# A change to a kernel

A Trainium2 kernel in Tile for eight cores. Each change is traced through the code before it is run; then its result is given, and at the end why.

## The inputs

From the reference program:

~~~python
D_MODEL = 1024
BATCH = 1
SEQ = 1024
DEPTH = 1
GRID_W = 64
Q_BLOCK = 128
ROPE_THETA = 10000.0
EPS = 1e-6
MLA_HEADS = 8
MLA_NOPE_DIM = 64
MLA_ROPE_DIM = 32
MLA_V_DIM = 64
Q_LORA_RANK = 256
KV_LORA_RANK = 128
GQA_HEADS = 8
GQA_KV_HEADS = 2
GQA_HEAD_DIM = 64
IN_COLS = (Q_LORA_RANK, KV_LORA_RANK, MLA_ROPE_DIM,
           GQA_HEADS * GQA_HEAD_DIM, GQA_KV_HEADS * GQA_HEAD_DIM, GQA_KV_HEADS * GQA_HEAD_DIM)
D_IN = sum(IN_COLS)
MLA_OUT = MLA_HEADS * MLA_V_DIM
GQA_OUT = GQA_HEADS * GQA_HEAD_DIM
D_MIX = MLA_OUT + GQA_OUT
D_FF = 2816
N_MOD = 9
kernel_name = "hybrid_mla_gqa_macaron_adaln_encoder"
_drawn_inputs = setup_float32
def setup_float32(seed: int = 0) -> dict:
    key = jax.random.key(0)
    ks = jax.random.split(key, 24)
    D, L = D_MODEL, DEPTH
    def w(k, shape, fan_in, mult=1.0):
        return jax.random.normal(k, shape, jnp.float32) * (fan_in ** -0.5) * mult
    def gain(k, shape):
        return 1.0 + 0.02 * jax.random.normal(k, shape, jnp.float32)
    return {
        "x": jax.random.normal(ks[0], (BATCH, SEQ, D), jnp.float32),
        "c": jax.random.normal(ks[1], (BATCH, D), jnp.float32),
        "w_ada": w(ks[2], (L, D, N_MOD * D), D, 0.5),
        "b_ada": 0.02 * jax.random.normal(ks[3], (L, N_MOD * D), jnp.float32),
        "g_ffn1": gain(ks[4], (L, D)),
        "w1_gu": w(ks[5], (L, D, 2 * D_FF), D),
        "w1_down": w(ks[6], (L, D_FF, D), D_FF),
        "g_mix": gain(ks[7], (L, D)),
        "w_in": w(ks[8], (L, D, D_IN), D),
        "g_q_lat": gain(ks[9], (L, Q_LORA_RANK)),
        "w_uq": w(ks[10], (L, Q_LORA_RANK, MLA_HEADS * (MLA_NOPE_DIM + MLA_ROPE_DIM)), Q_LORA_RANK),
        "g_kv_lat": gain(ks[11], (L, KV_LORA_RANK)),
        "w_ukv": w(ks[12], (L, KV_LORA_RANK, MLA_HEADS * (MLA_NOPE_DIM + MLA_V_DIM)), KV_LORA_RANK),
        "g_qhead": gain(ks[13], (L, GQA_HEAD_DIM)),
        "g_khead": gain(ks[14], (L, GQA_HEAD_DIM)),
        "g_out_mla": gain(ks[15], (L, MLA_OUT)),
        "g_out_gqa": gain(ks[16], (L, GQA_OUT)),
        "w_out": w(ks[17], (L, D_MIX, D), D_MIX),
        "g_ffn2": gain(ks[18], (L, D)),
        "w2_gu": w(ks[19], (L, D, 2 * D_FF), D),
        "w2_down": w(ks[20], (L, D_FF, D), D_FF),
        "g_final": gain(ks[21], (D,)),
    }
def setup_float32(seed=0):
    import zlib
    import numpy as np
    out = dict(_drawn_inputs(seed))
    spreads = {}
    factors = {'g_ffn1': 8.0,
     'g_mix': 8.0,
     'g_q_lat': 8.0,
     'g_kv_lat': 8.0,
     'g_qhead': 8.0,
     'g_khead': 8.0,
     'g_out_mla': 64.0,
     'g_out_gqa': 64.0,
     'g_ffn2': 22.379,
     'g_final': 7.561}
    for name, (base, spread) in spreads.items():
        noise = np.random.default_rng([zlib.crc32(name.encode()), seed]).standard_normal(out[name].shape)
        drawn = base * np.exp(spread * noise) if base else spread * noise
        out[name] = __import__('jax').numpy.asarray(drawn.astype(out[name].dtype))
    for name, factor in factors.items():
        out[name] = (out[name] * factor).astype(out[name].dtype)
    return out
def setup_inputs():
    return {k: jnp.asarray(v).astype(jnp.bfloat16) for k, v in setup_float32(0).items()}
~~~

## The kernel

This version passes the check below. Parts that the changes do not touch are left out, as marked.

~~~python
import numpy as np
import ml_dtypes
import concourse.bass as bass
import concourse.tile as tile
from concourse import mybir
from concourse.libnrt import PhysicalAddress, logical_to_physical_core_id, get_dma_mask_from_physical
BF = mybir.dt.bfloat16
F32 = mybir.dt.float32
HF = mybir.dt.float16
I32 = mybir.dt.int32
AF = mybir.ActivationFunctionType
ALU = mybir.AluOpType
# ... lines 13 to 42 left out
def kernel(tc, ins, outs):
    nc = tc.nc
    V, S, G, PE = nc.vector, nc.scalar, nc.gpsimd, nc.tensor
# ... lines 46 to 48 left out
    root = ExitStack()
    with root:
        root.enter_context(tc.manual_schedule(engines={POOL, mybir.EngineType.SP}))
        def pool(name, bufs=1, **kw):
            return root.enter_context(tc.sbuf_pool(name=name, bufs=bufs, **kw))
        per = pool("per")
        ring = pool("ring", bufs=11)
        def wtile(name):
            return ring.tile([128, 4096], BF, name=name, tag="w")
        ident = per.tile([128, 128], BF, name="ident")
        identh = per.tile([128, 128], HF, name="identh")
        identf = per.tile([128, 128], F32, name="identf")
        onesh = per.tile([128, 128], HF, name="onesh")
        onesb = per.tile([128, 1], BF, name="onesb")
        rows2 = per.tile([32, 128], BF, name="rows2")
        rows = per.tile([128, 128], BF, name="rows")
        vecT = per.tile([128, 107], F32, name="vecT")
        modT = per.tile([128, 72], F32, name="modT")
        gt1 = per.tile([128, 8], F32, name="gt1")
        gt2 = per.tile([128, 8], F32, name="gt2")
        Am = per.tile([128, 8], F32, name="Am")
        A2 = per.tile([128, 8], F32, name="A2")
        A1 = per.tile([128, 8], F32, name="A1")
        qgT = [per.tile([128, 4, 128], HF, name=f"qgT{q}") for q in range(2)]
        qmT = [per.tile([128, 4, 128], HF, name=f"qmT{q}") for q in range(2)]
        rope = per.tile([128, 192], F32, name="rope")
        gq = per.tile([128, 64], BF, name="gq")
        gk = per.tile([128, 64], BF, name="gk")
# ... lines 77 to 84 stand in the diff
        wsrc = per.tile([128, 512], BF, name="wsrc")
        w_uq = per.tile([128, 2, 768], BF, name="w_uq")
        w_uk = per.tile([128, 8, 128], BF, name="w_uk")
        w_ukv = per.tile([128, 8, 2, 64], BF, name="w_ukv")
        kT_m = per.tile([128, 8, 8, 128], HF, name="kT_m")
        v_m = per.tile([128, 8, 8, 65], BF, name="v_m")
        kT_g = per.tile([128, 8, 2, 128], HF, name="kT_g")
        v_g = per.tile([128, 8, 2, 65], BF, name="v_g")
        mg1 = per.tile([128, 8, 16], F32, name="mg1")
        mg2 = per.tile([128, 8, 24], F32, name="mg2")
        mg3 = per.tile([128, 8, 32], F32, name="mg3")
        small = pool("small", bufs=2)
        tmp = pool("tmp", bufs=3)
        sq = pool("sq", bufs=4)
        hneg = per.tile([128, 8], F32, name="hneg")
# ... lines 100 to 114 stand in the diff
        early = early_cm.__enter__()
        cT = early.tile([128, 1], BF, name="cT")
        xT = early.tile([128, 8, 128], BF, name="xT")
        yrecv = early.tile([128, 8, 128], HF, name="yrecv")
        xp = early.tile([128, 1024], BF, name="xp")
        xo = early.tile([128, 1024], BF, name="xo")
        V.memset(wsrc[:], 0.0)
        warm_act = small.tile([128, 1], F32, name="warm_act")
        S.dma_start(out=cT[:], in_=ins["c"][0, :].unsqueeze(1))
        S.activation(warm_act[:], wsrc[:, 0:1], AF.Tanh)
        nc.sync.dma_start(out=wada[:, 0:2048], in_=ins["w_ada"][0, :, 0:2048])
        pid = nc.sync.partition_id()
        par = pid % 2
        nc.sync.dma_start(out=xo[:], in_=ins["x"][0, bass.ds(par * 128, 128), :])
        nc.sync.dma_start(out=xp[:], in_=ins["x"][0, bass.ds((1 - par) * 128, 128), :])
        def load_rows(eng, t, lo, n, ap):
            eng.dma_start(out=t[lo:lo + n, :], in_=ap.rearrange("(r p) -> r p", p=128))
        G.dma_start(out=ident[:], in_=ident_d[:, :])
        load_rows(G, rows, 0, 72, ins["b_ada"][0, :])
        load_rows(G, rows, 72, 8, ins["g_ffn1"][0, :])
# ... lines 135 to 137 left out
        def load_w1(lst, nm, base, i, gate=False):
            t = wtile(f"w1{nm}{i}")[:].rearrange("p (k f) -> p k f", k=8)[:, :, :g1w[i]]
            if gate:
                G.memset(t[0:1, 0, 0:1], 0.0)
            nc.sync.dma_start(out=t, in_=ins["w1_gu"][0, :, bass.ds(par * HALF + (base + g1o[i]), g1w[i])].rearrange("(k p) f -> p k f", p=128))
            lst.append(t)
        load_w1(wa1, "a", 0, 0)
        def loads_2():
            load_w1(wb1, "b", 2816, 0, True)
            for i in range(1, 4):
                load_w1(wa1, "a", 0, i)
                load_w1(wb1, "b", 2816, i)
                if i == 1:
                    nc.sync.dma_start(out=wada[:, 2048:5120], in_=ins["w_ada"][0, :, 2048:5120])
            load_rows(nc.sync, rows2, 0, 8, ins["g_mix"][0, :])
            load_rows(nc.sync, rows2, 8, 8, ins["g_ffn2"][0, :])
            load_rows(nc.sync, rows2, 16, 4, ins["g_out_mla"][0, :])
            load_rows(nc.sync, rows2, 20, 4, ins["g_out_gqa"][0, :])
            load_rows(nc.sync, rows2, 24, 2, ins["g_q_lat"][0, :])
            load_rows(nc.sync, rows2, 26, 1, ins["g_kv_lat"][0, :])
            for i in range(3):
                n = min(4, 11 - 4 * i)
                t = wtile(f"w1d{i}")[:].rearrange("p (k f) -> p k f", k=4)[:, :n, :]
                nc.sync.dma_start(out=t, in_=ins["w1_down"][0, i * 512:i * 512 + n * 128, :].rearrange("(k p) f -> p k f", p=128))
# ... lines 162 to 183 left out
        ps1 = ps1_cm.__enter__()
        def bank(p, dt=F32, name="bk"):
            return p.tile([128, 512] if dt == F32 else [128, 1024], dt, name=name, tag="bk")
# ... lines 187 to 195 left out
        def ada(lo, n, gath, stream, ps=None):
            ps = ps if ps is not None else bank(ps1)
# ... lines 198 to 205 left out
        def warm(n, ps=None):
            ps = ps if ps is not None else bank(ps1)
            for _ in range(n):
                PE.matmul(ps[:], lhsT=wsrc[:, 0:128], rhs=wsrc[:], start=True, stop=True)
# ... lines 210 to 252 left out
        def glu(ps, dst):
            th = tmp.tile([128, 256], F32, name="th", tag="th")
            u = tmp.tile([128, 256], F32, name="u", tag="u")
            S.activation(th[:], ps[:, 0:256], AF.Tanh, scale=0.5)
            V.scalar_tensor_tensor(u[:], th[:], 1.0, ps[:, 0:256], op0=ALU.add, op1=ALU.mult)
            V.scalar_tensor_tensor(dst, u[:], 1.0 / 32, ps[:, 256:512], op0=ALU.mult, op1=ALU.mult)
# ... lines 259 to 262 left out
        for i in range(4):
            if i == 0:
# ... lines 265 to 269 left out
                for cc_ in range(2):
                    glu(p2[cc_], act1[:, cc_, :])
                ch = 2
                continue
            for cc_ in range(3):
                ps = bank(ps1)
                up1(ps, wa1[i], 0, cc_)
                up1(ps, wb1[i], 256, cc_)
                glu(ps, act1[:, ch, :])
# ... lines 279 to 281 left out
        psv = bank(ps1, BF)
        PE.transpose(psv[:, :27], rows2[:27, :], ident[:27, :27])
        V.tensor_copy(vecT[:, 80:107], psv[:, :27])
        mods(16, 24, mg2)
        V.tensor_scalar(gt1[:], modT[:, 16:24], 8.0, None, op0=ALU.mult)
        V.scalar_tensor_tensor(Am[:], modT[:, 32:40], 1.0, vecT[:, 80:88], op0=ALU.add, op1=ALU.mult)
        shm, gtm, sh2 = modT[:, 24:32], modT[:, 40:48], modT[:, 48:56]
        for q in range(2):
            psx = bank(ps1, BF)
            for j in range(4):
                PE.transpose(psx[:, j * 128:(j + 1) * 128], xo[:, (q * 4 + j) * 128:(q * 4 + j + 1) * 128], ident[:])
            S.copy(xT[:, q * 4:q * 4 + 4, :], psx[:, :512].rearrange("p (j t) -> p j t", j=4))
        ysend = early.tile([128, 8, 128], HF, name="ysend")
        order = tc.manual_schedule(engines={mybir.EngineType.PE})
        order.__enter__()
        def down1(j, lo, ps, o, start, stop):
            for k in range(11):
                PE.matmul(ps[:, o:o + 128], lhsT=wd1[k // 4][:, k % 4, j * 128:(j + 1) * 128], rhs=act1[:, k, lo:lo + 128], start=(start and k == 0), stop=(stop and k == 10))
        for qs in ((0, 1), (2,), (3,)):
            pd = {q: bank(ps1) for q in qs}
            for ks in (range(9), (9, 10)):
                for q in qs:
                    for e in range(2):
                        for k in ks:
                            PE.matmul(pd[q][:, e * 128:e * 128 + 128], lhsT=wd1[k // 4][:, k % 4, (2 * q + e) * 128:(2 * q + e + 1) * 128], rhs=act1[:, k, 0:128],
                                      start=(e == 0 and k == 0), stop=(e == 1 and k == 10))
            for q in qs:
                (V.tensor_copy if q % 2 else S.copy)(ysend[:, 2 * q:2 * q + 2, :], pd[q][:, :256].rearrange("p (e t) -> p e t", e=2))
        with tc.collective(replica_groups=GROUPS, shared_outs=[yrecv[:]], sems=1, stream="y1") as cc:
            (s,) = cc.sems
            for arm in tc.SwitchCoreId([POOL], n=128):
                cc.remote_dma(yrecv[:], ysend[:], remote_sem=s, **_peer(arm, (arm.logical % 8) ^ 1))
            loads_3()
            cc.wait_inc(s, 16, acquire=[yrecv[:]])
# ... lines 316 to 350 stand in the diff
        def own1(j):
            b, o = slot[j]
            down1(j, 128, own[b], o, o == 0, False)
        def add1(b, js):
            n_ = 128 * len(js)
            PE.matmul(own[b][:, :n_], lhsT=identh[:], rhs=yrecv[:, js[0]:js[0] + len(js), :], start=False, stop=True)
# ... lines 357 to 362 stand in the diff
        add1(1, (2, 3))
        own1(4)
        own1(5)
        for j in range(4):
            n1.stat(j)
# ... lines 368 to 372 left out
        for j in (4, 5, 6):
            n1.stat(j)
        warm(2, wb1_)
        n1.stat(7)
        early_cm.__exit__(None, None, None)
        wa2, wb2, wd2 = [], [], []
        w2q = []
        for i in range(6):
            n = min(512, 2816 - 512 * i)
            for lst, base, nm in ((wa2, 0, "a"), (wb2, 2816, "b")):
                w2q.append((lst, f"w2{nm}{i}", n, ins["w2_gu"][0, :, base + i * 512:base + i * 512 + n].rearrange("(k p) f -> p k f", p=128)))
        def load_w2(n_tiles, gate=False):
            for _ in range(n_tiles):
                lst, nm, n, src = w2q.pop(0)
                t = wtile(nm)[:].rearrange("p (k f) -> p k f", k=8)[:, :, :n]
                if gate:
                    G.memset(t[0:1, 0, 0:1], 0.0)
                    gate = False
                nc.sync.dma_start(out=t, in_=src)
                lst.append(t)
        def loads_4():
# ... lines 394 to 400 stand in the diff
                t = wtile(f"w2d{i}")[:].rearrange("p (k f) -> p k f", k=4)[:, :n, :]
# ... lines 402 to 407 stand in the diff
        GSq = mid.tile([128, 64], HF, name="GSq")
        GCk = mid.tile([128, 64], F32, name="GCk")
        GSk = mid.tile([128, 64], F32, name="GSk")
        def halves(ap, w):
            return ap.rearrange("p (b s w) -> p b s w", b=2, s=2)
        def table(gc, gs, g):
            V.tensor_tensor(gc[:], rope[:, 0:64], g[:], op=ALU.mult)
            for s_ in range(2):
                V.tensor_tensor(halves(gs[:], 16)[:, :, s_, :], halves(rope[:, 64:128], 16)[:, :, s_, :], halves(g[:], 16)[:, :, 1 - s_, :], op=ALU.mult)
        vsg = mid.tile([128, 2, 65], BF, name="vsg")
        ksg = mid.tile([64, 2, 128], HF, name="ksg")
        vsm = mid.tile([128, 8, 65], BF, name="vsm")
        ksm = mid.tile([96, 8, 128], HF, name="ksm")
        kpe = mid.tile([128, 128], HF, name="kpe")
        mBg = mid.tile([128, 136], HF, name="mBg")
        mBm = mid.tile([128, 136], HF, name="mBm")
        qgn = mid.tile([128, 8, 64], HF, name="qgn")
        qmn = mid.tile([128, 800], HF, name="qmn")
        sj = mid.tile([128, 256], BF, name="sj")
        ada3 = []
        psa = bank(ps1)
# ... lines 429 to 435 stand in the diff
        G.memset(kpe[:], 0.0)
        G.memset(mBg[:], 0.0)
        G.memset(mBm[:], 0.0)
        G.memset(qmn[:, 768:800], 0.0)
        G.tensor_copy(w_uk[:, :, 0:64], w_ukv[:, :, 0, :])
        V.tensor_scalar(gq[:], gq[:], 0.125, None, op0=ALU.mult)
        table(GCq, GSq, gq)
        def rope_sum(E, t1, t2, src, H, D, C, Sn):
            w = D // 4
            E.tensor_tensor(t1, src, C.unsqueeze(1).to_broadcast([128, H, D]), op=ALU.mult)
            def v5(ap, s_):
                return ap.rearrange("p h (b s w) -> p h b s w", b=2, s=2)[:, :, :, s_, :]
            for s_ in range(2):
                sn = Sn.rearrange("p (b s w) -> p b s w", b=2, s=2)[:, :, s_, :].unsqueeze(1).to_broadcast([128, H, 2, w])
                E.tensor_tensor(v5(t2, s_), v5(src, 1 - s_), sn, op=ALU.mult)
            return t1, t2
        def f32t(nm, H, D, tag=None, dt=F32):
            if tag is not None:
                return mid.tile([128, H * D], dt, name=nm, tag=tag)[:].rearrange("p (h d) -> p h d", h=H)
            return mid.tile([128, H, D], dt, name=nm)[:]
        C32, S32 = rope[:, 128:160], rope[:, 160:192]
        ssk = mid.tile([128, 2], F32, name="ssk")
# ... lines 458 to 470 stand in the diff
        ksq = f32t("ksq", 2, 64, "pa")
        S.activation(ksq, kv3, AF.Square, scale=0.125)
        S.copy(zk2, kv3)
        S.copy(vsg[:, :, 0:64], pzk[:, 128:256].rearrange("p (h d) -> p h d", h=2))
        V.tensor_reduce(ssk[:], ksq, axis=AX.X, op=ALU.add)
        V.tensor_scalar(ssk[:], ssk[:], EPS, None, op0=ALU.add)
        rpow(rsk[:], ssk[:], 2)
        tk1, tk2 = rope_sum(V, f32t("tk1", 2, 64), f32t("tk2", 2, 64), zk2, 2, 64, GCk[:], GSk[:])
        V.tensor_tensor(tk1, tk1, tk2, op=ALU.add)
        kn = mid.tile([128, 2, 64], HF, name="kn")
# ... lines 481 to 491 stand in the diff
        ssl = mid.tile([128, 2], F32, name="ssl")
        rsl = mid.tile([128, 2], F32, name="rsl")
        q_copy(0)
        S.activation(sj[:, 0:128], pzl[:, 0:128], AF.Square, scale=128 ** -0.5, accum_out=ssl[:, 0:1])
        S.copy(zl2[:], pzl[:, 0:128])
        S.copy(zp2, pzl[:, 128:160].unsqueeze(1))
        t1, t2 = f32t("ta1", 8, 64, "ta1", HF), f32t("ta2", 8, 64, "ta2", HF)
        def q_stat(q):
            hh = slice(q * 4, q * 4 + 4)
            V.tensor_reduce(ssq[:, hh], qsq[q], axis=AX.X, op=ALU.add)
            V.tensor_scalar(ssq[:, hh], ssq[:, hh], EPS, None, op0=ALU.add)
        def q_rs(q):
            hh = slice(q * 4, q * 4 + 4)
            rpow(rsq[:, hh], ssq[:, hh], 4)
        def q_rot(q):
            hh = slice(q * 4, q * 4 + 4)
            rope_sum(V, t1[:, hh, :], t2[:, hh, :], zq2[:, hh, :], 4, 64, GCq[:], GSq[:])
            V.tensor_tensor(t1[:, hh, :], t1[:, hh, :], t2[:, hh, :], op=ALU.add)
# ... lines 510 to 522 stand in the diff
        kvT = mid.tile([128, 128], HF, name="kvT")
        qlT = mid.tile([128, 2, 128], HF, name="qlT")
        qflat = qgn[:].rearrange("p h d -> p (h d)")
        psts = [bank(ps1, HF)]
        def q_half(q):
            hh = slice(q * 4, q * 4 + 4)
            V.tensor_tensor(qgn[:, hh, :], t1[:, hh, :], rsq[:, hh].unsqueeze(2).to_broadcast([128, 4, 64]), op=ALU.mult)
            for h in range(4):
                o = (q * 4 + h) * 64
                w_ = 64 if h == 3 else 128
                PE.transpose(psts[q][:w_, h * 128:(h + 1) * 128], qflat[:, o:o + w_], identh[:])
        def q_evac(E, lo, n):
            q = lo // 4
            E(qgT[q][0:64, lo % 4:lo % 4 + n, :], psts[q][0:64, (lo % 4) * 128:(lo % 4 + n) * 128].rearrange("p (h t) -> p h t", h=n))
        gql = mid.tile([128, 2], F32, name="gql")
        S.activation(sj[:], pzu[:, :256], AF.Square, scale=1.0 / 16, accum_out=ssl[:, 1:2])
        S.copy(zu2[:], pzu[:, :256])
        G.tensor_scalar(ssl[:, 0:1], ssl[:, 0:1], EPS, None, op0=ALU.add)
        rpow(rsl[:, 0:1], ssl[:, 0:1], 1)
# ... lines 542 to 552 stand in the diff
        V.tensor_scalar(gql[:], vecT[:, 104:106], 96 ** -0.5, None, op0=ALU.mult)
        G.tensor_scalar(ssl[:, 1:2], ssl[:, 1:2], EPS, None, op0=ALU.add)
        rpow(rsl[:, 1:2], ssl[:, 1:2], 1)
        G.tensor_tensor(dgl[:, 1, :], identh[:], rsl[:, 1:2].to_broadcast([128, 128]), op=ALU.mult)
        ada3[0]()
        def lat_kv(pl):
            PE.matmul(pl[:, 0:128], lhsT=zl2[:], rhs=dgl[:, 0, :], start=True, stop=True)
            S.activation(kvT[:], pl[:, 0:128], AF.Copy, scale=vecT[:, 106:107])
# ... lines 561 to 567 stand in the diff
            for k in range(2):
                S.activation(qlT[:, k, :], pl[:, k * 128:128 + k * 128], AF.Copy, scale=gql[:, k:k + 1])
        ps1_cm.__exit__(None, None, None)
        osbs = [mid.tile([128, 512], HF, name=f"osb{g}", tag=f"ta{g + 1}") for g in (0, 1)]
        ssos = [mid.tile([128, 3], F32, name=f"sso{g}") for g in (0, 1)]
        with tc.sbuf_pool(name="ptp", bufs=3) as ptp, tc.psum_pool(name="pS", bufs=2, reuse_waits="tile") as pS, tc.psum_pool(name="pT", bufs=2, reuse_waits="tile") as pT, \
                tc.psum_pool(name="pO", bufs=1, reuse_waits="tile") as pO:
            def heads():
                for h in range(8):
                    kv = h // 4
                    yield dict(h=h, K=128, row=64, qT=qgT[h // 4][:, h % 4, :], mB=(mBg, mBm)[h % 2], kT=lambda lo, n, kv=kv: kT_g[:, lo:lo + n, kv, :],
                               v=lambda kt, kv=kv: v_g[:, kt, kv, :], scale=1.0, oc=4, gcol=100)
                for h in range(8):
                    yield dict(h=h, K=128, row=96, qT=qmT[h // 4][:, h % 4, :], mB=(mBg, mBm)[h % 2], kT=lambda lo, n, h=h: kT_m[:, lo:lo + n, h, :],
                               v=lambda kt, h=h: v_m[:, kt, h, :], scale=1.0, oc=0, gcol=96)
            def score_mm(d):
                h, K = d["h"], d["K"]
                ps = d["s"] = pS.tile([128, 1024], F32, name="s", tag="s")
                for q in range(2):
                    PE.matmul(ps[:, q * 512:(q + 1) * 512], lhsT=d["qT"][0:K, :], rhs=d["kT"](q * 4, 4), start=True, stop=True)
            def smax(d):
                V.tensor_reduce(d["mB"][:, d["row"] + d["h"]:d["row"] + d["h"] + 1], d["s"][:], axis=AX.X, op=ALU.max)
            def rowmax(d):
                pm = d["pm"] = pO.tile([128, 128], F32, name="pm", tag="pm")
                PE.matmul(pm[:], lhsT=d["mB"][:, d["h"]:d["h"] + 128], rhs=identh[:], start=True, stop=True)
            def rowcopy(d):
                row = d["row"]
                S.copy(d["qT"][row:row + 1, :], d["pm"][row:row + 1, :])
            def scoresT(d, q):
                if q == 0:
                    d["pt"] = ptp.tile([128, 8, 128], BF, name="pt", tag="pt")
                st = d["st"] = pT.tile([128, 4, 128], F32, name="st", tag="st")
                for i in range(4):
                    PE.matmul(st[:, i, :], lhsT=d["kT"](q * 4 + i, 1).rearrange("p o t -> p (o t)"), rhs=d["qT"][0:d["K"], :], start=True, stop=True)
            def expo(d, q):
                S.activation(d["pt"][:, q * 4:q * 4 + 4, :], d["st"][:], AF.Exp)
            state = {}
            def values(d):
                h = d["h"]
                if h % 4 == 0:
                    state["o"] = pO.tile([128, 4, 65], F32, name="o", tag="o")
                o = d["o"] = state["o"]
                for kt in range(8):
                    PE.matmul(o[:, h % 4, :], lhsT=d["pt"][:, kt, :], rhs=d["v"](kt), start=(kt == 0), stop=(kt == 7))
            def finish(d, lo, n, col):
# ... lines 613 to 645 left out
            def opm():
                return pO.tile([128, 4, 128], F32, name="ot", tag="pm")
            def transpose_q(q):
                pst = pO.tile([128, 1024], HF, name="qt", tag="pm")
# ... lines 650 to 666 left out
            def mla_q(q):
                psq = pO.tile([128, 512], F32, name="psq", tag="pm")
                for k in range(2):
                    PE.matmul(psq[:, :384], lhsT=qlT[:, k, :], rhs=w_uq[:, k, q * 384:(q + 1) * 384], start=(k == 0), stop=(k == 1))
                src = psq[:, :384].rearrange("p (h d) -> p h d", h=4)
                S.copy(qmv[:, q * 4:q * 4 + 4, 0:64], src[:, :, 0:64])
                V.tensor_copy(qp2[:, q * 4:q * 4 + 4, :], src[:, :, 64:96])
            def q_rope():
                tq1, tq2 = rope_sum(G, f32t("tq1", 8, 32, "pa"), f32t("tq2", 8, 32, "pb"), qp2, 8, 32, C32, S32)
                G.tensor_tensor(qmv[:, :, 64:96], tq1, tq2, op=ALU.add)
            def kvm_gather():
                allgather([(kT_m[0:96], ksm[:]), (v_m[:], vsm[:])], "kvm")
# ... lines 679 to 683 left out
            if True:
                accs = []
                wide = []
                def acc_tile(p, w, nm, tag):
                    t = p.tile([128, w], F32, name=nm, tag=tag)
                    wide.append(t)
                    accs.append(t[:, 0:256].rearrange("p (e t) -> p e t", e=2))
                def proj(b, ks, first):
                    for e in range(2):
                        j = 2 * b + e
                        for n_, k in enumerate(ks):
                            PE.matmul(accs[b][:, e, :], lhsT=w_out[:, k, j * 128:(j + 1) * 128], rhs=oT[:, k, :],
                                      start=(first and e == 0 and n_ == 0), stop=(not first and e == 1 and n_ == len(ks) - 1))
                lat_kv(pT.tile([128, 512], F32, name="pl", tag="st"))
                score_mm(hs[0])
                for t in range(n + 4):
# ... lines 700 to 708 left out
                        scoresT(pr, 0)
                        expo(pr, 0)
                        scoresT(pr, 1)
                    if 1 <= t <= n:
                        rowmax(hs[t - 1])
# ... lines 714 to 719 stand in the diff
                        score_mm(hs[t + 1])
                    if 0 <= t - 3 < n:
                        values(hs[t - 3])
                    if sqr:
# ... lines 724 to 727 left out
                    if t == 1:
# ... lines 729 to 731 left out
                        q_half1(pO.tile([128, 1024], HF, name="pq1", tag="pm"))
# ... lines 733 to 738 left out
                    if t in (6, 8):
                        transpose_q(t // 2 - 3)
                    if t == 9:
                        mods(40, 32, mg3)
# ... lines 743 to 748 stand in the diff
                        transpose_o(hs[7], (2 * t - 26, 2 * t - 25), (opm,))
                    if t in (n, n + 1):
                        acc_tile(pS, 1024, "acc", "s")
                        proj(t - n, (4, 5, 6, 7), True)
                    if t == n + 2:
                        for b in (2, 3):
                            acc_tile(pT, 512, "acct", "st")
                            proj(b, (4, 5, 6, 7), True)
# ... lines 757 to 788 stand in the diff
            else:
# ... lines 790 to 796 stand in the diff
        ofin = late.tile([128, 1024], BF, name="ofin")
        rsf = late.tile([128, 2], F32, name="rsf")
# ... lines 799 to 805 stand in the diff
            P = slice(h * 64, h * 64 + 64)
            if j == 7:
                V.tensor_reduce(sst[P], ssf[P, 0:3], axis=AX.X, op=ALU.add)
                V.tensor_scalar(sst[P], sst[P], EPS, None, op0=ALU.add)
            PE.transpose(px[:, e * 128:(e + 1) * 128], x3T[:, j, :], identf[:])
            if e:
                jk = late.tile([128, 256], BF, name="jk", tag="jk")
                S.activation(jk[P], px[P, :256], AF.Square, scale=1.0 / 32, accum_out=ssf[P, q:q + 1])
                V.tensor_tensor(ofin[P, q * 256:(q + 1) * 256], px[P, :256], gfin[P, q * 256:(q + 1) * 256], op=ALU.mult)
        def send(h):
            P = slice(h * 64, h * 64 + 64)
            G.tensor_tensor(sst[P], sst[P], ssf[P, 3:4], op=ALU.add)
            rpow(rsf[P, h:h + 1], sst[P], 1, P)
            V.tensor_scalar(ofin[P, 0:768], ofin[P, 0:768], rsf[P, h:h + 1], None, op0=ALU.mult)
            S.activation(ofin[P, 768:1024], ofin[P, 768:1024], AF.Copy, scale=rsf[P, h:h + 1])
            with tc.collective(replica_groups=GROUPS, shared_outs=[gat[:, h]], sems=1, stream=f"out{h}") as cc:
                for arm in tc.SwitchCoreId([POOL], n=128):
                    r = arm.logical % 8
                    D = slice((r % 2) * 64, (r % 2) * 64 + 64)
                    cc.remote_dma(gat[D, h, r // 2, :], ofin[P, :], remote_sem=cc.sems[0], **_peer(arm, 0))
                    if r == 0:
                        tot = 0
                        for p in range(8):
                            qp = logical_to_physical_core_id(arm.logical + p, arm.node_id_4)
                            tot += get_dma_mask_from_physical(qp, arm.pa.phys).bit_count()
                        cc.wait_inc(cc.sems[0], tot, acquire=[gat[:, h]])
        def store(h):
            for u in range(2):
                (nc.scalar if h and u else nc.sync).dma_start(out=ov[h, u], in_=gat[u * 64:u * 64 + 64, h])
        for h in range(2):
            T = slice(h * 64, h * 64 + 64)
# ... lines 837 to 864 stand in the diff
        send(1)
        store(1)
        order.__exit__(None, None, None)
~~~

## The check

Each version is built for the chip and then run in the instruction-level simulator with its race detector on. The run must end, and the outputs must be finite and agree with the reference within bounds. A version can fail by a data race, a semaphore race, a deadlock, NaN or inf, wrong values, a read of memory that it has not written, or a refusal by the build. The simulator fills memory that was never written with NaN and refuses most reads of bytes that still belong to an earlier tile. Tile gives a tile its slot at its first write; tiles of one tag take their slots in the order in which the code first writes them, while other ready work may be reordered; a deadlock over slots is found when the kernel is built.

## Change 1, to the kernel above

~~~diff
--- before.py
+++ after.py
@@ -77,8 +77,10 @@
         gfin = per.tile([128, 1024], BF, name="gfin")
         x1T = per.tile([128, 8, 128], F32, name="x1T")
         hT = per.tile([128, 8, 128], HF, name="hT")
+        Rs = per.tile([128, 128], HF, name="Rs")
         oT = per.tile([128, 8, 128], HF, name="oT")
         x2T = per.tile([128, 8, 128], F32, name="x2T")
+        act2a = per.tile([128, 4, 128], HF, name="act2a")
         w_reg = per.tile([128, 9216], BF, name="w_reg")
         wada = w_reg[:, :9216]
         w_out = w_reg[:, :8192].rearrange("p (k f) -> p k f", k=8)
@@ -100,15 +102,15 @@
         V.memset(hneg[:], -0.5)
         def rpow(out, v, n, part=slice(None)):
             G.tensor_tensor(out, v, hneg[part, :n], op=ALU.pow)
-        def allgather(pairs, stream, between=None):
+        def allgather(pairs, stream, pre=None):
             dsts = [d for d, _ in pairs]
             with tc.collective(replica_groups=GROUPS, shared_outs=dsts, sems=len(pairs), stream=stream) as cc:
+                if pre is not None:
+                    pre()
                 incs = []
                 for s, (dst, src) in zip(cc.sems, pairs):
                     pat = "R p f -> S p R f" if len(src.shape) == 2 else "R p a f -> S p R a f"
                     incs.append(cc.remote_dma_broadcast_einops(dst, src, remote_sem=s, repeat=pat))
-                if between is not None:
-                    between()
                 for s, inc, dst in zip(cc.sems, incs, dsts):
                     cc.wait_inc(s, inc, acquire=[dst])
         early_cm = tc.sbuf_pool(name="early", bufs=1)
@@ -316,35 +318,39 @@
         order2 = tc.manual_schedule(engines={mybir.EngineType.Activation, mybir.EngineType.DVE})
         order2.__enter__()
         class NormT:
-            def __init__(self, ss, xs, A, sh, dst):
-                self.ss, self.xs, self.A, self.sh, self.dst = ss, xs, A, sh, dst
+            def __init__(self, ss, xs, A, sh, xa, dst):
+                self.ss, self.xs, self.A, self.sh, self.xa, self.dst = ss, xs, A, sh, xa, dst
                 self.t = {}
             def square(self, j):
                 t = self.t[j] = sq.tile([128, 128], BF, name="sqt", tag="sqt")
                 S.activation(t[:], self.xs[:, j, :], AF.Square, scale=1.0 / 32)
+            def scale(self, j, E):
+                if E is S:
+                    S.activation(self.xa[:, j, 0:128], self.xs[:, j, :], AF.Copy, scale=self.A[:, j:j + 1])
+                else:
+                    E.tensor_scalar(self.xa[:, j, 0:128], self.xs[:, j, :], self.A[:, j:j + 1], None, op0=ALU.mult)
             def stat(self, j):
                 PE.matmul(self.ss[:, 0:1], lhsT=self.t[j][:], rhs=onesb[:], start=(j == 0), stop=(j == 7))
-            def rstd(self, R, wb, between=None, nw=4):
+            def rstd(self, between=None):
                 vs = small.tile([128, 2], F32, name="vs", tag="vs")
                 V.tensor_scalar(vs[:, 0:1], self.ss[:, 0:1], EPS, None, op0=ALU.add)
                 rpow(vs[:, 1:2], vs[:, 0:1], 1)
                 if between is not None:
                     between()
-                dg = sq.tile([128, 128], HF, name="dg", tag="dg")
-                V.tensor_scalar(dg[:], identh[:], vs[:, 1:2], None, op0=ALU.mult)
-                self.R = R
-                warm(nw, wb)
-                PE.matmul(self.R[:, :128], lhsT=onesh[:], rhs=dg[:], start=True, stop=True)
-                warm(2, wb)
+                self.dg = small.tile([128, 128], HF, name="dg", tag="dg")
+                V.tensor_scalar(self.dg[:], identh[:], vs[:, 1:2], None, op0=ALU.mult)
+            def spread(self, R):
+                PE.matmul(R[:, :128], lhsT=onesh[:], rhs=self.dg[:], start=True, stop=True)
+                V.tensor_copy(Rs[:], R[:, :128])
             def apply(self):
-                for j in range(8):
-                    t = sq.tile([128, 128], F32, name="hv", tag="hv")
-                    V.scalar_tensor_tensor(t[:], self.xs[:, j, :], self.A[:, j:j + 1], self.R[:, :128], op0=ALU.mult, op1=ALU.mult)
-                    if j % 3 == 2:
-                        G.tensor_scalar(self.dst[:, j, :], t[:], self.sh[:, j:j + 1], None, op0=ALU.add)
-                    else:
-                        S.activation(self.dst[:, j, :], t[:], AF.Identity, bias=self.sh[:, j:j + 1])
-        n1 = NormT(bank(ps1, name="ss"), x1T, Am, shm, hT)
+                for lo, n_ in ((0, 2), (2, 3), (5, 3)):
+                    V.tensor_tensor(self.dst[:, lo:lo + n_, :], self.xa[:, lo:lo + n_, 0:128], Rs[:].unsqueeze(1).to_broadcast([128, n_, 128]), op=ALU.mult)
+                    for j in range(lo, lo + n_):
+                        if j % 2:
+                            V.tensor_scalar(self.dst[:, j, :], self.dst[:, j, :], self.sh[:, j:j + 1], None, op0=ALU.add)
+                        else:
+                            S.activation(self.dst[:, j, :], self.dst[:, j, :], AF.Identity, bias=self.sh[:, j:j + 1])
+        n1 = NormT(bank(ps1, name="ss"), x1T, Am, shm, oT, hT)
         wb1_ = bank(ps1, name="wb")
         own = [bank(ps1, name="own") for _ in range(5)]
         slot = {0: (0, 0), 1: (0, 128), 2: (1, 0), 3: (1, 128), 4: (2, 0), 5: (2, 128), 6: (3, 0), 7: (4, 0)}
@@ -357,6 +363,7 @@
             for j in js:
                 V.scalar_tensor_tensor(x1T[:, j, :], own[b][:, slot[j][1]:slot[j][1] + 128], gt1[:, j:j + 1], xT[:, j, :], op0=ALU.mult, op1=ALU.add)
                 n1.square(j)
+                n1.scale(j, S)
         for j in range(4):
             own1(j)
         add1(0, (0, 1))
@@ -394,7 +401,6 @@
             G.memset(w_out[0:1, 0, 0:1], 0.0)
             nc.sync.dma_start(out=w_out, in_=ins["w_out"][0].rearrange("(k p) f -> p k f", p=128))
             load_w2(1)
-            nc.sync.dma_start(out=gfin[:], in_=ins["g_final"][:].unsqueeze(0).to_broadcast([128, 1024]))
             load_w2(len(w2q))
             for i in range(6):
                 n = min(4, 22 - 4 * i)
@@ -402,6 +408,7 @@
                 nc.sync.dma_start(out=t, in_=ins["w2_down"][0, i * 512:i * 512 + n * 128, :].rearrange("(k p) f -> p k f", p=128))
                 wd2.append(t)
         load_w2(1)
+        nc.sync.dma_start(out=gfin[:], in_=ins["g_final"][:].unsqueeze(0).to_broadcast([128, 1024]))
         mid_cm = tc.sbuf_pool(name="mid", bufs=1, reuse_waits="tile")
         mid = mid_cm.__enter__()
         GCq = mid.tile([128, 64], HF, name="GCq")
@@ -429,7 +436,10 @@
         def n1_between():
             table(GCk, GSk, gk)
             ada3.append(ada(40, 32, mg3, "mod3", psa))
-        n1.rstd(bank(ps1, name="R"), wb1_, n1_between, nw=2)
+        n1.rstd(n1_between)
+        warm(2, wb1_)
+        n1.spread(bank(ps1, name="R"))
+        warm(2, wb1_)
         n1.apply()
         G.memset(vsg[:, :, 64:65], 1.0)
         G.memset(vsm[:, :, 64:65], 1.0)
@@ -458,13 +468,13 @@
         rsk = mid.tile([128, 2], F32, name="rsk")
         ssq = mid.tile([128, 8], F32, name="ssq")
         rsq = mid.tile([128, 8], F32, name="rsq")
-        pzk, pzq, pzl, pzu = bank(ps1), bank(ps1), bank(ps1), bank(ps1)
+        pzk, pzq, pzl, pzu, pzr = [bank(ps1) for _ in range(5)]
         def zmm(*cols):
             for k in range(8):
                 for ps, lo, n in cols:
                     PE.matmul(ps[:, :n], lhsT=hT[:, k, :], rhs=w_in[k][:, lo:lo + n], start=(k == 0), stop=(k == 7))
         zmm((pzk, 928, 256))
-        zmm((pzq[:, 0:256], 416, 256))
+        zmm((pzq, 416, 256))
         zmm((pzl, 256, 160))
         kv3 = pzk[:, 0:128].rearrange("p (h d) -> p h d", h=2)
         zk2 = f32t("zk2", 2, 64)
@@ -481,11 +491,11 @@
         V.tensor_tensor(kn[:], tk1, rsk[:].unsqueeze(2).to_broadcast([128, 2, 64]), op=ALU.mult)
         zq2 = f32t("zq2", 8, 64, dt=HF)
         qsq = [f32t(f"qsq{q}", 4, 64, t_) for q, t_ in ((0, "pb"), (1, "pa"))]
-        qv3 = pzq[:].rearrange("p (h d) -> p h d", h=8)
+        qv3 = [t_[:, 0:256].rearrange("p (h d) -> p h d", h=4) for t_ in (pzq, pzr)]
         def q_copy(q):
             hh = slice(q * 4, q * 4 + 4)
-            S.activation(qsq[q], qv3[:, hh, :], AF.Square, scale=0.125)
-            S.copy(zq2[:, hh, :], qv3[:, hh, :])
+            S.activation(qsq[q], qv3[q], AF.Square, scale=0.125)
+            S.copy(zq2[:, hh, :], qv3[q])
         zl2 = mid.tile([128, 128], HF, name="zl2")
         zu2 = mid.tile([128, 256], HF, name="zu2")
         zp2 = f32t("zp2", 1, 32)
@@ -510,13 +520,12 @@
         q_stat(0)
         pst = bank(ps1, HF)
         PE.transpose(pst[:, :128], kn[:].rearrange("p h d -> p (h d)"), identh[:])
-        zmm((pzq[:, 256:512], 672, 256))
+        zmm((pzr[:, 0:256], 672, 256))
         zmm((pzu, 0, 256))
+        V.tensor_copy(ksg[:, 0, :], pst[0:64, :128])
         V.tensor_copy(ksg[:, 1, :], pst[64:128, :128])
-        S.copy(ksg[:, 0, :], pst[0:64, :128])
-        allgather([(kT_g[0:64], ksg[:]), (v_g[:], vsg[:])], "kvg")
+        allgather([(kT_g[0:64], ksg[:]), (v_g[:], vsg[:])], "kvg", lambda: q_rs(0))
         load_w2(1, True)
-        q_rs(0)
         q_rot(0)
         q_copy(1)
         dgl = mid.tile([128, 2, 128], HF, name="dgl")
@@ -542,11 +551,8 @@
         q_half(0)
         q_stat(1)
         q_rs(1)
-        wq_ = bank(ps1)
-        warm(2, wq_)
         V.tensor_scalar(dgl[:, 0, :], identh[:], rsl[:, 0:1], None, op0=ALU.mult)
-        q_evac(V.tensor_copy, 2, 2)
-        q_evac(S.copy, 0, 2)
+        q_evac(V.tensor_copy, 0, 4)
         tp1, tp2 = rope_sum(G, f32t("tp1", 1, 32), f32t("tp2", 1, 32), zp2, 1, 32, C32, S32)
         G.tensor_tensor(kpe[:, 64:96].unsqueeze(1), tp1, tp2, op=ALU.add)
         q_rot(1)
@@ -561,7 +567,6 @@
         def q_half1(ps):
             psts.append(ps)
             q_half(1)
-            q_evac(V.tensor_copy, 4, 4)
         def lat_q(pl):
             for k in range(2):
                 PE.matmul(pl[:, k * 128:128 + k * 128], lhsT=zu2[:, k * 128:(k + 1) * 128], rhs=dgl[:, 1, :], start=True, stop=True)
@@ -714,6 +719,8 @@
                         rowcopy(hs[t - 1])
                     if t < n:
                         smax(hs[t])
+                    if t == 2:
+                        q_evac(V.tensor_copy, 4, 4)
                     if pr:
                         expo(pr, 1)
                     if t + 1 < n:
@@ -743,6 +750,8 @@
                     if t == 10:
                         V.tensor_scalar(gt2[:], modT[:, 64:72], 8.0, None, op0=ALU.mult)
                         V.scalar_tensor_tensor(A2[:], modT[:, 56:64], 1.0, vecT[:, 88:96], op0=ALU.add, op1=ALU.mult)
+                        xa = kT_g[:].rearrange("p r h t -> p r (h t)")
+                        V.tensor_copy(xa[:, :, 128:129], sh2.unsqueeze(2))
                     if t == 11:
                         norm_o(hs[7], G)
                     if t in (13, 14):
@@ -757,32 +766,74 @@
                 norm_o(hs[15], V)
                 warm(3, wide[1][:, 512:1024])
                 transpose_o(hs[15], (0, 1, 2, 3), (lambda: pO.tile([128, 4, 128], F32, name="ot1", tag="pm"), lambda: pO.tile([128, 2, 128], F32, name="ot2", tag="o")))
-                ss2 = wide[0][:, 512:1024]
-                n2 = NormT(ss2, x2T, A2, sh2, hT)
+                n2 = NormT(pO.tile([128, 512], F32, name="ss2", tag="pm"), x2T, A2, sh2, xa, hT)
                 for b in range(4):
                     proj(b, (0, 1, 2, 3), False)
                     for e in range(2):
                         j = 2 * b + e
                         V.scalar_tensor_tensor(x2T[:, j, :], accs[b][:, e, :], gtm[:, j:j + 1], x1T[:, j, :], op0=ALU.mult, op1=ALU.add)
                         n2.square(j)
+                        if j in (1, 3, 4):
+                            n2.scale({1: 0, 3: 1, 4: 2}[j], S)
+                for j in range(4, 8):
+                    n2.scale(j, V)
+                n2.scale(3, S)
+                def raw(c2, u, k):
+                    for b, wl in enumerate((wa2, wb2)):
+                        for e in range(2):
+                            c = c2 * 2 + e
+                            o = b * 512 + e * 129
+                            PE.matmul(u[:, o:o + 129], lhsT=wl[c // 4][:, k, (c % 4) * 128:(c % 4 + 1) * 128], rhs=xa[:, k, 0:129],
+                                      start=(k == 0 and e == 0), stop=(k == 7 and e == 1))
+                def glu_raw(c2, u):
+                    uv = u[:].rearrange("p (b w) -> p b w", b=2)[:, :, 0:258].rearrange("p b (e w) -> p b e w", e=2)
+                    bb = small.tile([128, 4], F32, name="bb", tag="bb")
+                    hb = small.tile([128, 4], F32, name="hb", tag="hb")
+                    V.tensor_copy(bb[:].rearrange("p (b e) -> p b e", b=2), uv[:, :, :, 128])
+                    V.tensor_scalar(hb[:, 0:2], bb[:, 0:2], 0.5, None, op0=ALU.mult)
+                    V.tensor_scalar(hb[:, 2:4], bb[:, 0:2], 1.0 / 32, None, op0=ALU.mult)
+                    tt = ptp.tile([128, 4, 128], F32, name=f"tt{c2}", tag="pt")
+                    for b in range(2):
+                        V.tensor_tensor(tt[:, 2 * b:2 * b + 2, :], uv[:, b, :, 0:128], Rs[:].unsqueeze(1).to_broadcast([128, 2, 128]), op=ALU.mult)
+                    th = tmp.tile([128, 256], F32, name="th", tag="th")
+                    ga = mid.tile([128, 256], F32, name=f"ga{c2}")
+                    gu = tmp.tile([128, 256], F32, name="u", tag="u")
+                    for e in range(2):
+                        f = slice(e * 128, e * 128 + 128)
+                        S.activation(th[:, f], tt[:, e, :], AF.Tanh, scale=0.5, bias=hb[:, e:e + 1])
+                        S.activation(ga[:, f], tt[:, e, :], AF.Identity, scale=1.0 / 32, bias=hb[:, 2 + e:3 + e])
+                    V.scalar_tensor_tensor(gu[:], th[:], 1.0, ga[:], op0=ALU.add, op1=ALU.mult)
+                    for e in range(2):
+                        V.scalar_tensor_tensor(act2a[:, 2 * c2 + e, :], tt[:, 2 + e, :], bb[:, 2 + e:3 + e], gu[:, e * 128:e * 128 + 128], op0=ALU.add, op1=ALU.mult)
+                u0 = pS.tile([128, 1024], F32, name="u0", tag="s")
+                for k in range(4):
+                    raw(0, u0, k)
                 for j in range(6):
                     n2.stat(j)
-                wb2_ = pO.tile([128, 512], F32, name="wb2", tag="pm")
-                warm(3, wb2_)
+                for k in range(4, 8):
+                    raw(0, u0, k)
                 for j in range(6, 8):
                     n2.stat(j)
-                n2.rstd(pO.tile([128, 128], F32, name="R2", tag="o"), wb2_, nw=6)
+                n2.rstd()
+                u1 = pS.tile([128, 1024], F32, name="u1", tag="s")
+                for k in range(8):
+                    if k == 3:
+                        n2.spread(pO.tile([128, 128], F32, name="R2", tag="o"))
+                    raw(1, u1, k)
                 n2.apply()
+                glu_raw(0, u0)
+                glu_raw(1, u1)
         order2.__exit__(None, None, None)
-        ps2 = root.enter_context(tc.psum_pool(name="ps2", bufs=8, reuse_waits="tile"))
+        psA = root.enter_context(tc.psum_pool(name="psA", bufs=4, reuse_waits="tile"))
+        psB = root.enter_context(tc.psum_pool(name="psB", bufs=4, reuse_waits="tile"))
         mid_cm.__exit__(None, None, None)
         late = root.enter_context(tc.sbuf_pool(name="late", bufs=1, reuse_waits="tile"))
-        act2 = late.tile([128, 22, 128], HF, name="act2")
-        for c2 in range(11):
-            ps = bank(ps2)
+        act2 = late.tile([128, 18, 128], HF, name="act2")
+        for c2 in range(2, 11):
+            ps = bank(psA if 6 <= c2 < 10 else psB)
             quad = [(wl[(c2 * 2 + e) // 4][:, :, ((c2 * 2 + e) % 4) * 128:((c2 * 2 + e) % 4 + 1) * 128], o + e * 128)
                     for wl, o in ((wa2, 0), (wb2, 256)) for e in range(2)]
-            if c2 == 0:
+            if c2 == 2:
                 for k in range(8):
                     for n_, (wt, o) in enumerate(quad):
                         PE.matmul(ps[:, o:o + 128], lhsT=wt[:, k, :], rhs=hT[:, k, :], start=(k == 0 and n_ == 0), stop=(k == 7 and n_ == 3))
@@ -790,7 +841,7 @@
                 for wt, o in quad:
                     for k in range(8):
                         PE.matmul(ps[:, o:o + 128], lhsT=wt[:, k, :], rhs=hT[:, k, :], start=(k == 0), stop=(k == 7))
-            glu(ps, act2[:, 2 * c2:2 * c2 + 2, :].rearrange("p a t -> p (a t)"))
+            glu(ps, act2[:, 2 * c2 - 4:2 * c2 - 2, :].rearrange("p a t -> p (a t)"))
         x3T = late.tile([128, 8, 128], F32, name="x3T")
         ssf = late.tile([128, 4], F32, name="ssf")
         sst = late.tile([128, 1], F32, name="sst")
@@ -799,7 +850,7 @@
         G.memset(x3T[:], 0.0)
         gat = kT_m[:].bitcast(BF).rearrange("p (h s) a t -> p h s (a t)", h=2)
         ov = outs[0][0, :, :].rearrange("(s u h t) f -> h u t s f", s=4, u=2, h=2)
-        pxs = [bank(ps2, name="px") for _ in range(4)]
+        pxs = [bank(psA, name="px") for _ in range(4)]
         def out_piece(h, j):
             q, e = j // 2, j % 2
             px = pxs[q]
@@ -837,28 +888,31 @@
             pend = {}
             def downs(j, ks):
                 if j not in pend:
-                    pend[j] = bank(ps2)
+                    pend[j] = bank(psB)
                 for k in ks:
-                    PE.matmul(pend[j][:, :64], lhsT=wd2[k // 4][:, k % 4, j * 128:(j + 1) * 128], rhs=act2[:, k, T], start=(k == 0), stop=(k == 21))
-            for j in range(8):
-                if h == 0 and j == 0:
-                    downs(0, range(20))
-                    downs(1, range(20))
-                    downs(0, (20, 21))
-                else:
-                    lo = 20 if h == 0 and j == 1 else 0
-                    downs(j, range(lo, 14))
-                    if h or j > 1:
-                        if h == 0 and j == 2:
-                            out_piece(0, 0)
-                        if j:
-                            out_piece(h, j - 1)
-                        else:
-                            out_piece(0, 7)
-                            send(0)
-                    downs(j, range(max(lo, 14), 22))
-                ps = pend[j]
-                V.scalar_tensor_tensor(x3T[:, j, T], ps[:, :64], gt2[:, j:j + 1], x2T[:, j, T], op0=ALU.mult, op1=ALU.add)
+                    PE.matmul(pend[j][:, :64], lhsT=wd2[k // 4][:, k % 4, j * 128:(j + 1) * 128], rhs=(act2a[:, k, T] if k < 4 else act2[:, k - 4, T]), start=(k == 0), stop=(k == 21))
+            def close(j):
+                V.scalar_tensor_tensor(x3T[:, j, T], pend[j][:, :64], gt2[:, j:j + 1], x2T[:, j, T], op0=ALU.mult, op1=ALU.add)
+            if h == 0:
+                for ks in (range(16), range(16, 20), range(20, 22)):
+                    for j in range(4):
+                        downs(j, ks)
+                        if ks[0] == 20:
+                            close(j)
+                todo = {4: (0, 1), 5: (2, 3), 6: (4, 5), 7: (6,)}
+                lo = 4
+            else:
+                todo = {j: (j - 1,) for j in range(1, 8)}
+                lo = 0
+            for j in range(lo, 8):
+                downs(j, range(14))
+                if j == 0:
+                    out_piece(0, 7)
+                    send(0)
+                for i in todo.get(j, ()):
+                    out_piece(h, i)
+                downs(j, range(14, 22))
+                close(j)
                 if h and j == 6:
                     store(0)
         out_piece(1, 7)
~~~

### Trace

1. Hunks in order.
- Adds `Rs` (256 B) and `act2a` (1 KiB) per partition.
- `allgather`: `between` after the sends becomes `pre` before them.
- `NormT`: new `xa` and `scale`; `rstd` split into `rstd` and `spread`; `apply` reads `xa` and `Rs`. n1 uses `oT` as `xa`.
- n1's add function gains `n1.scale(j, S)`.
- The `gfin` load moves ahead of the `mid` pool.
- n1's `rstd`, `warm`, `spread` are spelled out.
- A fifth bank `pzr` takes q columns 672..927; `q_copy` reads two banks; `wq_` is gone.
- `ksg` copies both go to V; `q_rs(0)` goes into the gather.
- `q_evac` for half 1 moves to t == 2.
- `xa` becomes a view of `kT_g`, with column 128 filled at t == 10.
- After attention: `ss2` under tag "pm", `u0`/`u1` under tag "s", `raw`, `glu_raw`, interleaved stats.
- `ps2` splits into `psA`/`psB`; `act2` has 18 chunks; the down loop is regrouped.

2. `pre`: `q_rs(0)` is `rpow` on G from `ssq[:, 0:4]`, which `q_stat(0)` on V writes earlier in the text. The sends read `ksg` and `vsg` only. Nothing in `q_rs(0)` reads the gather's result, and on G it stands ahead of the sends, so it cannot wait on it.

3. n1: is all of `oT` written before `apply`? The add function calls `n1.scale(j, S)` for each j it closes; the printed slots cover j = 0..7. `apply` takes (0,2), (2,3), (5,3), which is 8 chunks, and every bias is added once: V for odd j, S for even. `Rs` is written by `spread` from `R[:, :128]`. One of the two inputs of the scaling multiply could have been PSUM, but both are SBUF and both start at partition 0. n1's squares: the stats for j = 0..3 are issued on PE before those for 4..7, and no PE line between them that is printed reads `oT`.

4. q half 1: does the later evacuation block tag "pm" (one buffer)? At t = 1 `pq1` takes the slot. At t = 2 PE's `rowmax(hs[1])` needs it back, so it waits for `q_evac` on V. V's line before that is `smax(hs[2])`, which needs `score_mm(hs[2])`; that was issued on PE at t = 1, in `score_mm(hs[t + 1])`, ahead of `q_half1`. V thus reaches `q_evac` without needing `rowmax(hs[1])`. The first use of `qgT[1]` is `score_mm(hs[4])` at t = 3, after the evacuation. Closed by the position of `score_mm(hs[t + 1])`.

5. `xa` on `kT_g`: [128, 8, 256]. The last reader of the old contents is `scoresT(hs[7], ...)`, with `pr` presumably lagging t by two (that line is left out), so t = 9. The V copy of `sh2` at t = 10 is later, and the overlap is tracked on the same tile. `modT[:, 48:56]` comes from `mods(40, 32, mg3)` at t = 9.

6. Numbers of `glu_raw`: column 128 of each 129-wide block holds W·sh2. Gate: tanh(0.5·tt + 0.5·bb), then (tt + bb)/32, then times (th + 1); up: (tt + bb). That is the same function as `glu`. `raw` writes columns 0..128 and 129..257 of a bank; start holds only at k = 0, e = 0, which clears the bits of the whole 2 KiB bank, so e = 1 overwrites at k = 0 and adds afterwards. The Trainium skill's PSUM page states exactly this idiom. The layout holds.

7. Now the order on S and PE in the n2 part. `order` holds PE and `order2` holds Activation and DVE, so all three run in textual order here. `sq = pool("sq", bufs=4)`, and `square` takes `sq.tile(..., tag="sqt")`: four slots. A slot comes back only after its reader, `n2.stat(j)` on PE.

S's list in the loop over b and e, with "j in (1, 3, 4)":
- j = 0: square(0), slot 0.
- j = 1: square(1), slot 1; scale(0).
- j = 2: square(2), slot 2.
- j = 3: square(3), slot 3; scale(1).
- j = 4: square(4), which needs slot 0 again; then scale(2).
- j = 5, 6, 7: square(5..7), slots 1..3 again.
- after the loop: `n2.scale(3, S)`.

PE's list: the `proj` calls for b = 0..3, then `for k in range(4): raw(0, u0, k)`, then `for j in range(6): n2.stat(j)`.

8. Question: can square(4) get its slot? It needs stat(0) done. On PE stat(0) stands after raw(0, u0, 0..3).
- raw k = 0 reads `xa[:, 0, 0:129]`: scale(0) is done, so it can run once `u0` has its slot (accs[0] read by V at j = 1).
- raw k = 1 reads chunk 1: scale(1) is done.
- raw k = 2 reads `xa[:, 2, 0:129]`: written by scale(2), which on S stands behind square(4).
- square(4) waits for stat(0), which on PE stands behind raw k = 2.

The cycle is square(4) → stat(0) → raw(0, u0, 2) → scale(2) → square(4). Chunk 3 repeats it more widely: scale(3) is behind square(7), which needs stat(3).

9. Could something open the cycle? The four slots of tag "sqt" might be larger in number elsewhere, but the pool line is printed with bufs=4 and the squares name no other pool. Slots left by n1 do not help: n1's tiles are all released by its stats, giving exactly four free ones. Reordering is excluded, since both engines are under manual schedules that are still open (`order2.__exit__` comes after `glu_raw`, `order.__exit__` at the end). The Trainium skill's TensorE page lets only weight loads move ahead; matmuls stay in program order. In the old code the stats followed the `proj` calls with no PE line waiting on S behind square(4), so the slots drained.

10. Remaining places, briefly. `tt` under tag "pt" is 4·128·4 = 2048 B, equal to `pt`. `act2a` chunks 0..3 and `act2` chunks 2·c2−4 for c2 = 2..10 give 0..17, matching `act2[:, k - 4, T]` for k up to 21. `pend` at h = 0 opens four tiles of `psB` at once, for j = 0..3, and `psB` has four. In the new `todo`, piece 7 of half 0 still goes out at h = 1, j = 0, before `send(0)`. No second fault is seen here.

11. Weighing: the cycle of step 8 holds on every schedule, because each edge is a slot release, a data dependency, or fixed engine order. Slots are assigned while the kernel is being scheduled, so the build should find it before any simulation. No refusal over operands was found that would come earlier. The forecast is a deadlock over the "sqt" slots.

Verdict before the run: it deadlocks (chance of passing: 4 in 100).

### Result

The version deadlocked.

~~~text
concourse.bass_interp.DeadlockException: Deadlock detected!
Tile sqt_1956 (needed by I-1957, InstActivation from kernel.py::326) is waiting for a slot of tag 'sqt' (without tag= or offset=, a tile's tag is its name) of pool 'sq' (bufs=4); all of that tag's slots are held by sqt_1926, sqt_1929, sqt_1941, sqt_1944.
Tile w2b5_1326 (needed by I-1327, InstDMACopy from kernel.py::398) is waiting for a slot of tag 'w' of pool 'ring' (bufs=11); all of that tag's slots are held by w2a0_1008, w2a1_1308, w2a2_1312, w2a3_1316, w2a4_1320, w2a5_1324, w2b0_1194, w2b1_1310, w2b2_1314, w2b3_1318, w2b4_1322.
If the tiles on a line above must be live at the same time, raise bufs= for their tag or give some of them another tag.
Core 0, ins I-1329, InstDMACopy from kernel.py::408 deadlocked waiting for instruction I-1327, InstDMACopy from kernel.py::398 to start in instruction I-1329
Core 0, ins I-1331, InstDMACopy from kernel.py::408 deadlocked waiting for instruction I-1329, InstDMACopy from kernel.py::408 to start in instruction I-1331
Core 0, ins I-1333, InstDMACopy from kernel.py::408 deadlocked waiting for instruction I-1331, InstDMACopy from kernel.py::408 to start in instruction I-1333
Core 0, ins I-1958, InstActivation from kernel.py::329 deadlocked waiting for instruction I-1957, InstActivation from kernel.py::326 to start in instruction I-1958
Core 0, ins I-1961, InstActivation from kernel.py::326 deadlocked waiting for instruction I-1958, InstActivation from kernel.py::329 to start in instruction I-1961
Core 0, ins I-1961, InstActivation from kernel.py::326 deadlocked waiting for instruction I-1957, InstActivation from kernel.py::326 to start in instruction I-1961
Core 0, ins I-1972, InstActivation from kernel.py::326 deadlocked waiting for instruction I-1961, InstActivati
~~~

## Trying a fix

Step 8 already found this cycle: I-1957, waiting for `sqt_1956`, is square(4), and I-1958 is scale(2) behind it. `w2b5_1326` merely waits for later weight reads. A repair must place stats 0 to 3 before `raw`, needing no extra SBUF. The message is cut.

~~~diff
--- before.py
+++ after.py
@@ -806,8 +806,10 @@
                     for e in range(2):
                         V.scalar_tensor_tensor(act2a[:, 2 * c2 + e, :], tt[:, 2 + e, :], bb[:, 2 + e:3 + e], gu[:, e * 128:e * 128 + 128], op0=ALU.add, op1=ALU.mult)
+                for j in range(4):
+                    n2.stat(j)
                 u0 = pS.tile([128, 1024], F32, name="u0", tag="s")
                 for k in range(4):
                     raw(0, u0, k)
-                for j in range(6):
+                for j in range(4, 6):
                     n2.stat(j)
                 for k in range(4, 8):
~~~

Stats 0 to 3 need only squares 0 to 3, so all four "sqt" slots return before any `raw`; squares 4 to 7 and the scales behind them can then run. The eight stats keep their order and flags, and `ss2` has its own bank. The patch adds no tile. What remains is a fault that the deadlock hid, in `glu_raw`, `psA`/`psB` or the fp16 values of `xa`; the count of slots there closes. Chance of passing: 83 in 100.

The patched version passed the check.

The run confirms that stats 0 to 3 ahead of `raw` let every "sqt" slot come back; the patched version was not run on a chip. It cures the fault for the check, with no buffer added. "A repair must place stats 0 to 3 before `raw`" is too strong: `raw` at k = 0 and k = 1 reads only chunks 0 and 1, scaled before `square(4)`, and at k = 2 it needs only stat 0 ahead of it. The chance of the call at k = 0 to run before squares 2 and 3 are done is given up.

## Why change 1 failed

The rule comes from the code's order and the message's slot report: on engines held to code order, a line that frees a slot may not stand behind a line whose operand is written only after that slot is taken again.

Before the change bufs=4 was safe: the stats followed the `proj` calls, with no TensorE line between that waited for a scale.

On a chip. The build stops while the instructions are being ordered, so no program exists and nothing reaches a chip.

The trace in hindsight. The forecast before the change's run was right, and step 8 decided it. Its wider remark on chunk 3 is why all of stats 0 to 3 go first: stat 0 alone would free `scale(2)` but not `scale(3)`, which stands behind `square(7)`. Step 4's "At t = 1 `pq1` takes the slot" rests partly on lines left out before `q_half1`, and step 5 marks its lag as presumed. Step 10 names no second fault, and the patched version passed with the lines it examined unchanged.

To carry over. When matmuls are put ahead of the stats that release a tag, on engines held to code order, count how many tiles the producing engine must write before the last operand those matmuls need. Either the tag has that many slots, here eight, or the stats that free the missing ones, here stats 0 to 3, come ahead of the matmuls that need those operands, or the operands are written before the slots run out, here `scale(2)` and `scale(3)` ahead of `square(4)`. The second was run here.
